# A change to a kernel

A Trainium2 kernel in Tile for eight cores. Each change is traced through the code before it is run; then its result is given, and at the end why.

## The inputs

From the reference program:

~~~python
D_MODEL = 1024
BATCH = 1
SEQ = 512
DEPTH = 1
EPS = 1e-6
SSM_EXPAND = 2
D_INNER = SSM_EXPAND * D_MODEL
SSM_HEAD_DIM = 64
N_SSM_HEADS = D_INNER // SSM_HEAD_DIM
N_SSM_GROUPS = 4
D_STATE = 128
SSM_CONV = 4
SSM_CHUNK = 128
CONV_DIM = D_INNER + 2 * N_SSM_GROUPS * D_STATE
D_SC = D_MODEL
SC_CONV = 3
N_ATT_HEADS = 16
ATT_HEAD_DIM = 64
ATT_V_DIM = 64
Q_LORA = 384
KV_LORA = 256
N_IDX_HEADS = 8
D_IDX = 64
TOPK_MAX = 256
Q_BLOCK = 128
ATT_SCALE = ATT_HEAD_DIM ** -0.5
IDX_SCALE = (N_IDX_HEADS * D_IDX) ** -0.5
N_EXPERT_GROUPS = 4
EXPERTS_PER_GROUP = 4
N_EXPERTS = N_EXPERT_GROUPS * EXPERTS_PER_GROUP
D_EXPERT = 512
TOP_K_EXPERTS = 2
SPLIT_SIZES = (D_INNER, CONV_DIM, N_SSM_HEADS,
               D_SC, D_SC, D_SC,
               Q_LORA, KV_LORA, D_IDX, N_IDX_HEADS,
               D_MODEL, D_MODEL, D_MODEL)
SPLIT_POINTS = tuple(int(v) for v in np.cumsum(SPLIT_SIZES)[:-1])
N_IN = int(sum(SPLIT_SIZES))
F32 = jnp.float32
~~~

The reference program's inputs, by name, type and shape, before any split over the cores:

~~~text
x: bfloat16 [1, 512, 1024]
norm1_g: bfloat16 [1, 1024]
w_in: bfloat16 [1, 1024, 12008]
ssm_conv_w: bfloat16 [1, 4, 3072]
ssm_conv_b: bfloat16 [1, 3072]
ssm_dt_bias: bfloat16 [1, 32]
ssm_a_log: bfloat16 [1, 32]
ssm_d: bfloat16 [1, 32]
ssm_norm_g: bfloat16 [1, 2048]
ssm_w_out: bfloat16 [1, 2048, 1024]
sc_conv_w: bfloat16 [1, 3, 1024]
sc_w_out: bfloat16 [1, 1024, 1024]
att_q_norm_g: bfloat16 [1, 384]
att_kv_norm_g: bfloat16 [1, 256]
idx_k_norm_g: bfloat16 [1, 64]
att_w_uq: bfloat16 [1, 384, 16, 64]
idx_w_q: bfloat16 [1, 384, 8, 64]
att_w_uk: bfloat16 [1, 16, 64, 256]
att_w_uv: bfloat16 [1, 16, 256, 64]
att_w_out: bfloat16 [1, 1024, 1024]
mix_w_out: bfloat16 [1, 1024, 1024]
norm2_g: bfloat16 [1, 1024]
moe_w_group: bfloat16 [1, 1024, 4]
moe_b_group: bfloat16 [1, 4]
moe_w_expert: bfloat16 [1, 1024, 16]
moe_b_expert: bfloat16 [1, 16]
moe_w_gate: bfloat16 [1, 16, 1024, 512]
moe_w_up: bfloat16 [1, 16, 1024, 512]
moe_w_down: bfloat16 [1, 16, 512, 1024]
final_norm_g: bfloat16 [1024]
~~~

## The kernel

This version passes the check below. Parts that the changes do not touch are left out, as marked.

~~~python
from concourse import mybir
import concourse.bass as bass
from concourse.masks import make_identity
AF = mybir.ActivationFunctionType
ALU = mybir.AluOpType
AX = mybir.AxisListType
bf = mybir.dt.bfloat16
f16 = mybir.dt.float16
f32 = mybir.dt.float32
G = [list(range(8))]
ALL = ("core_a", "core_b", "hbm")
EPS = 1e-6
DBG = None
def input_shard_spec():
    return {
        "sc_conv_w": (None, None, ALL),
        "ssm_d": (None, ALL),
        "moe_w_gate": (None, ALL, None, None),
        "moe_w_up": (None, ALL, None, None),
        "moe_w_down": (None, ALL, None, None),
    }
def kernel(tc, ins, outs):
# ... lines 23 to 25 left out
    V, S, P, T, D = nc.vector, nc.scalar, nc.gpsimd, nc.tensor, nc.sync
    W = ins["w_in"]
    def dbg(name, ap):
        if DBG is None:
            return
        t = nc.dram_tensor(name, list(ap.shape), ap.dtype)
        DBG[name] = 1
        D.dma_start(out=t[tuple(slice(None) for _ in ap.shape)], in_=ap)
    def exchange(dst, src, **kw):
        with tc.collective(replica_groups=G, shared_outs=[dst], sems=1) as cc:
            (recv,) = cc.sems
            inc = cc.remote_dma_broadcast_einops(dst, src, remote_sem=recv, **kw)
            cc.wait_inc(recv, inc, acquire=[dst])
    with tc.sbuf_pool(name="ov", bufs=1) as ov, tc.sbuf_pool(name="sb", bufs=1) as pool, \
            tc.sbuf_pool(name="wk", bufs=2) as wk, tc.psum_pool(name="ps", bufs=4) as pp, tc.manual_schedule(engines={mybir.EngineType.SP, mybir.EngineType.Pool}):
        def psum(tag, dt=f32, n=512):
            return pp.tile([128, n], dt, name="ps_" + tag, tag=tag, bufs=dict(p=3, l=2, t=2, o=1)[tag])
        def psa(dt=f32, n=512, tag="p"):
            return psum(tag, dt, n)
        def psb(dt=f32, n=512):
            return psum("l", dt, n)
        def sb(shape, dt, name, tag=None):
            if isinstance(tag, int):
                return ov.tile(shape, dt, name=name, offset=tag)
            return pool.tile(shape, dt, name=name, tag=tag or name)
        def tmpf(shape=(128, 512), dt=f32):
            return wk.tile(list(shape), dt, name="tmpf", tag="tmpf", bufs=6)
        def urgent():
            g = tc.high_priority()
            g.__enter__()
            return lambda: g.__exit__(None, None, None)
        def after(dma, ins):
            tc.add_manual_dep(dma.ins, ins.ins.name, mybir.DependencyInfo(
                mybir.DependencyClass.Sync, mybir.DependencyReason.DATA), reason="bulk load behind an exchange")
        x_own = sb([64, 1024], bf, "x_own")
        D.dma_start(out=x_own[:], in_=ins["x"][0, bass.ds(pid * 64, 64), :])
# ... lines 62 to 67 left out
        D.dma_start(out=wlat[:, :, 712:744], in_=W[0, :, 5120:5152].rearrange("(k p) n -> p k n", p=128))
        hi, lo = slice(64, 128), slice(0, 64)
        def wcols(t, at, off, n, step):
            return D.dma_start(out=t[:, :, at:at + n],
                        in_=W[0, :, bass.ds(step + off, n)].rearrange("(k p) n -> p k n", p=128))
        gq = sb([64, 384], bf, "gq")
        D.dma_start(out=gq[:], in_=ins["att_q_norm_g"][0:1, :].to_broadcast([64, 384]))
        gkv = sb([128, 384], bf, "gkv")
        D.dma_start(out=gkv[hi, 0:256], in_=ins["att_kv_norm_g"][0:1, :].to_broadcast([64, 256]))
        D.dma_start(out=gkv[hi, 256:320], in_=ins["idx_k_norm_g"][0:1, :].to_broadcast([64, 64]))
        D.dma_start(out=gkv[hi, 320:352], in_=ins["ssm_dt_bias"][0:1, :].to_broadcast([64, 32]))
        D.dma_start(out=gkv[hi, 352:384], in_=ins["ssm_a_log"][0:1, :].to_broadcast([64, 32]))
# ... lines 80 to 99 left out
        def rstd(dst, ss, inv, n, np_=slice(0, 128)):
            V.tensor_scalar(out=dst, in0=ss, scalar1=inv, scalar2=EPS, op0=ALU.mult, op1=ALU.add)
            P.tensor_tensor(out=dst, in0=dst, in1=mhalf[np_].to_broadcast([np_.stop - np_.start, n]), op=ALU.pow)
# ... lines 103 to 116 left out
        def send(n, dst, src, **kw):
            inc = cc.remote_dma_broadcast_einops(dst, src, remote_sem=cc.sems[n], **kw)
            cc.wait_inc(cc.sems[n], inc, acquire=[dst])
# ... lines 120 to 225 left out
        after(D.dma_start(out=wqi[:], in_=ins["idx_w_q"][0].rearrange("(k p) h d -> p k (h d)", p=128)), gate_h)
        after(wcols(wS, 256, 4096, 128, (pid // 2) * 128), gate_h)
        wuq = sb([128, 3, 1024], bf, "wuq", 14976)
        after(D.dma_start(out=wuq[:], in_=ins["att_w_uq"][0].rearrange("(k p) h d -> p k (h d)", p=128)), gate_kv)
        after(wcols(wS, 384, 4608, 128, (pid // 2) * 128), gate_dd)
        wuk = sb([128, 8, 256], bf, "wuk", 21120)
        D.dma_start(out=wuk[:], in_=ins["att_w_uk"][0].rearrange("(hp two) d r -> (two d) hp r", two=2))
# ... lines 233 to 237 left out
        D.dma_start(out=wuv[:], in_=ins["att_w_uv"][0].rearrange("h (p two) v -> p h (two v)", two=2).rearrange("p h (two v) -> p h two v", two=2))
# ... lines 239 to 249 left out
        D.dma_start(out=wr[:, :, 0:4], in_=ins["moe_w_group"][0].rearrange("(k p) n -> p k n", p=128))
        D.dma_start(out=wr[:, :, 4:20], in_=ins["moe_w_expert"][0].rearrange("(k p) n -> p k n", p=128))
        br = sb([128, 20], bf, "br")
        D.dma_start(out=br[:, 0:4], in_=ins["moe_b_group"][0:1, :].to_broadcast([128, 4]))
        D.dma_start(out=br[:, 4:20], in_=ins["moe_b_expert"][0:1, :].to_broadcast([128, 16]))
        def wfull(src, n, name, at):
            t = sb([128, n, 1024], bf, name, at)
            for j in range(0, n, 2):
                D.dma_start(out=t[:, j:j + 2, :],
                            in_=ins[src][0, j * 128:(j + 2) * 128, :].rearrange("(k p) n -> p k n", p=128))
            return t
        def proj(wt, off, gates=(None, None)):
            ps = psum("p")
            i = 0
            for hl in range(2):
                for k in range(8):
                    m = T.matmul(ps[:], wt[:, k, off:off + 128], hA[:, :, hl, k, :], start=(i == 0), stop=(i == 15))
                    if k == 0 and gates[hl] is not None:
                        after(m, gates[hl])
                    i += 1
            return ps
# ... lines 271 to 283 left out
        def chain(*gens):
            for g in gens:
                yield from g
        def run(g, n=None):
            while n is None or n > 0:
                try:
                    next(g)
                except StopIteration:
                    return
                n = None if n is None else n - 1
        xsT = sb([128, 2, 512], f32, "xsT", 135168)
        BT = sb([128, 512], f32, "BT")
        CT = sb([128, 512], f32, "CT")
# ... lines 297 to 352 left out
        def topk():
            cur = score
            for r in range(16):
                with tc.high_priority():
                    V.max(out=top[:, r * 8:(r + 1) * 8], in_=cur[:])
                yield
                if r < 15:
                    with tc.high_priority():
                        V.match_replace(out=work[:], in_to_replace=top[:, r * 8:(r + 1) * 8], in_values=cur[:], imm_value=-3e38)
                    cur = work
                    yield
        tk_gen = topk()
        def weave(a, b):
            for _ in b:
                run(a, 1)
# ... lines 368 to 383 left out
        def q_lat(rt, par_):
            pl_ = psum("l")
            b0 = par_ * 64
            for hp in range(8):
                for hl in range(2):
                    T.matmul(pl_[:, hp * 64:(hp + 1) * 64], wuk[b0:b0 + 64, hp, rt * 128:(rt + 1) * 128],
                             qs[b0:b0 + 64, hl, hp, :], start=(hl == 0), stop=(hl == 1))
            plv = pl_[:].rearrange("p (a b) -> p a b", a=8)
            S.activation(ql[:, rt, 0, :, par_, :], plv, AF.Copy)
            yield
            V.tensor_tensor(out=ql[:, rt, 1, :, par_, :], in0=plv, in1=ql[:, rt, 0, :, par_, :], op=ALU.subtract)
            yield
# ... lines 396 to 422 left out
        def zpart(j, ps):
            th = tmpf()
            S.activation(th[:], ps[:], AF.Tanh, scale=0.5)
            yield
            V.scalar_tensor_tensor(out=zs[:, j, :], in0=th[:], scalar=1.0, in1=ps[:], op0=ALU.add, op1=ALU.mult)
            yield
        kvt = sb([128, 2, 4, 256], f16, "kvt", 153600)
        def kv_tok():
            for hl in range(2):
                pt = psum("t", f16, 1024)
                for kt in range(4):
                    for rt in range(2):
                        for b in range(2):
                            T.transpose(pt[b * 64:b * 64 + 64, kt * 256 + rt * 128:kt * 256 + rt * 128 + 128],
                                        kvA[:, 2 * kt + b, 2 + 2 * hl + rt, :], id16[:])
                S.activation(kvt[:, hl].rearrange("p a b -> p (a b)"), pt[:], AF.Copy)
                yield
# ... lines 440 to 480 left out
        def selw(idn, a):
            return (id232 if idn is id32 else id216)[:, a].rearrange("p a b -> p (a b)")
# ... lines 483 to 529 left out
        def side():
# ... lines 531 to 570 left out
                psv = ps[:, 0:256].rearrange("p (a b) -> p a b", a=4)
                if c == 0:
                    V.tensor_copy(st[:, 0], psv)
                else:
                    V.tensor_tensor(out=st[:, c], in0=st[:, c - 1],
                                    in1=dend[:, c, :].unsqueeze(2).to_broadcast([128, 4, 64]), op=ALU.mult)
                    V.tensor_tensor(out=st[:, c], in0=st[:, c], in1=psv, op=ALU.add)
            yield
            def decay(h):
                dec = ov.tile([128, 512], f32, name="dec%d" % h, offset=81920 + (h % 2) * 4096)
                Cd = ov.tile([128, 512], f32, name="Cd%d" % h, offset=81920 + (h % 2) * 4096 + 2048)
                ps = psum("p")
                for c in range(4):
                    T.matmul(ps[:, c * 128:(c + 1) * 128], ddk[:, c, 4 + h:5 + h].to_broadcast([128, 128]), tri[:],
                             start=True, stop=True)
                for c in range(4):
                    V.tensor_scalar(out=dec[:, c * 128:(c + 1) * 128], in0=ps[:, c * 128:(c + 1) * 128],
                                    scalar1=cs[:, c, h:h + 1], scalar2=0.0, op0=ALU.subtract, op1=ALU.min)
                S.activation(dec[:], dec[:], AF.Exp)
                P.tensor_tensor(out=dec[:], in0=dec[:], in1=cbm[:].rearrange("p a b -> p (a b)"), op=ALU.mult)
                S.activation(Cd[:], ps[:], AF.Exp)
                P.tensor_tensor(out=Cd[:], in0=Cd[:], in1=CT[:], op=ALU.mult)
                return dec, Cd
            for j in range(2):
                dcs = []
                for h2 in range(2):
                    dcs.append(decay(2 * j + h2))
                    yield
                    yield
                ps = psum("p")
                for c in range(4):
                    cs_ = slice(c * 128, (c + 1) * 128)
                    for h2 in range(2):
                        T.matmul(ps[h2 * 64:h2 * 64 + 64, cs_], xdt[:, c, 2 * j + h2, :], dcs[h2][0][:, cs_],
                                 start=True, stop=(c == 0), skip_group_check=True)
                    if c > 0:
                        for h2 in range(2):
                            T.matmul(ps[h2 * 64:h2 * 64 + 64, cs_], st[:, c - 1, 2 * j + h2, :], dcs[h2][1][:, cs_],
                                     start=False, stop=True, skip_group_check=True)
                yt = tmpf()
                V.scalar_tensor_tensor(out=yt[:], in0=xsT[:, j, :], scalar=dskip[:, j:j + 1], in1=ps[:],
                                       op0=ALU.mult, op1=ALU.add)
                V.scalar_tensor_tensor(out=ygs[:, :, j, :], in0=yt[:].rearrange("p (s t) -> p s t", s=8), scalar=0.5,
                                       in1=zs[:, j, :].rearrange("p (s t) -> p s t", s=8), op0=ALU.mult, op1=ALU.mult)
                yield
            exchange(ygA[:], ygs[:], rearrange="R p S a f -> S p R a f")
            exchange(uA[:], us[:], rearrange="R p S f -> S p R f")
            yield "X"
            done = urgent()
            ygf = ygA[:].rearrange("p r a t -> p (r a) t")
            sq = sb([128, 16, 64], f32, "sq", 81920)
            done_at["sq"] = S.activation(sq[:], ygf, AF.Square)
            ygn = sb([128, 16, 64], f32, "ygn", 135168)
            P.tensor_tensor(out=ygn[:], in0=ygf, in1=par[:, 23:39].unsqueeze(2).to_broadcast([128, 16, 64]), op=ALU.mult)
            sq4 = sb([128, 4, 64], f32, "sq4")
            V.tensor_reduce(out=sq4[:], in_=sq[:].rearrange("p (g k) t -> p g t k", g=4), axis=AX.X, op=ALU.add)
            pg = psum("p", f32, 4)
            for g in range(4):
                T.matmul(pg[0:64, g:g + 1], sq4[:, g, :], ones32[:, 0:1], start=True, stop=True, skip_group_check=True)
            ssg = sb([64, 4], f32, "ssg")
            V.tensor_scalar(out=ssg[:], in0=pg[0:64, 0:4], scalar1=1.0 / 512, scalar2=EPS, op0=ALU.mult, op1=ALU.add)
            P.tensor_tensor(out=ssg[:], in0=ssg[:], in1=mhalf[0:64].to_broadcast([64, 4]), op=ALU.pow)
            done()
            yield
            done = urgent()
            dg = sb([64, 4, 64], f32, "dg")
            done_at["dg"] = V.tensor_tensor(out=dg[:], in0=id32[0:64, 0:64].unsqueeze(1).to_broadcast([64, 4, 64]),
                            in1=ssg[:].unsqueeze(2).to_broadcast([64, 4, 64]), op=ALU.mult)
            pg = psum("p", f32, 256)
            T.matmul(pg[:, 0:256], ones32[0:64, :], dg[:].rearrange("p a b -> p (a b)"), start=True, stop=True)
            V.tensor_tensor(out=ygn[:].rearrange("p (g k) t -> p g k t", g=4), in0=ygn[:].rearrange("p (g k) t -> p g k t", g=4),
                            in1=pg[:, 0:256].rearrange("p (g t) -> p g t", g=4).unsqueeze(2).to_broadcast([128, 4, 4, 64]), op=ALU.mult)
            done()
            yield
            with tc.high_priority():
                yg2 = split(ygn[:], "yg2", 139264)
            yield
            rY = tmpf([128, 8, 64])
            for _ in outproj(wso, lambda k: yg2[:, :, k, :], 16, "pp", rY):
                yield
            V.scalar_tensor_tensor(out=mg[:], in0=gA[:, :, 0, :], scalar=1.0, in1=rY[:],
                                   op0=ALU.add, op1=ALU.mult)
            yield
        def gates():
            for n in range(3):
                ps = proj(wX, 384 + n * 128)
                S.activation(gs_[:, :, n, :], ps[:].rearrange("p (s t) -> p s t", s=8), AF.Tanh, scale=0.5)
                if n == 2:
                    exchange(gA[:], gs_[:], rearrange="R p S a f -> S p R a f")
                yield
        def short_conv():
            rU = tmpf([128, 8, 64])
            u2 = split(uA[:], "u2", 86016, done_at)
            yield
            yield from outproj(wco, lambda k: u2[:, :, k, :], 8, "pp", rU)
            V.scalar_tensor_tensor(out=rU[:], in0=gA[:, :, 1, :], scalar=1.0, in1=rU[:],
                                   op0=ALU.add, op1=ALU.mult)
            V.tensor_tensor(out=mg[:], in0=mg[:], in1=rU[:], op=ALU.add)
            yield
        def split(src, name, tag, ops={}):
            t = sb([128, 2] + list(src.shape[1:]), f16, name, tag)
            ops["hi"] = S.activation(t[:, 0], src, AF.Copy)
            ops["lo"] = V.tensor_tensor(out=t[:, 1], in0=src, in1=t[:, 0], op=ALU.subtract)
            return t
        def outproj(w, rhs, n, banks, res, ops={}):
            pss = [psum(t) for t in banks]
            for dt in range(8):
                at = dt % 4 * 128
                for k in range(n):
                    ops[dt] = T.matmul(pss[dt // 4][:, at:at + 128], w[:, k, dt * 128:(dt + 1) * 128], rhs(k),
                             start=(k == 0), stop=(k == n - 1), skip_group_check=True)
                if dt % 4 == 3:
                    pv = pss[dt // 4][:].rearrange("p (a x t) -> p a x t", a=4, x=2)
                    rv = res[:, dt - 3:dt + 1, :]
                    S.activation(rv, pv[:, :, 1, :], AF.Copy)
                    V.tensor_tensor(out=rv, in0=rv, in1=pv[:, :, 0, :], op=ALU.add)
                if dt % 2:
                    yield
        mg = sb([128, 8, 64], f32, "mg", "x_own")
        po = psum("o")
        def attention():
            def logits(hp):
                pl = psum("l")
                i = 0
                for rt in range(2):
                    for (a, b) in ((0, 0), (0, 1), (1, 0)):
                        T.matmul(pl[:], ql[:, rt, a, hp].rearrange("p a b -> p (a b)"), kvA[:, :, 2 + 2 * b + rt, :],
                                 start=(i == 0), stop=(i == 5))
                        i += 1
                lg = tmpf()
                V.scalar_tensor_tensor(out=lg[:], in0=pl[:], scalar=0.125, in1=mneg[:], op0=ALU.mult, op1=ALU.add)
                mx = wk.tile([128, 1], f32, name="mx", tag="mx", bufs=2)
                V.tensor_reduce(out=mx[:], in_=lg[:], axis=AX.X, op=ALU.max, negate=True)
                sm = wk.tile([128, 1], f32, name="sm", tag="sm", bufs=2)
                S.activation(lg[:], lg[:], AF.Exp, bias=mx[:, 0:1], accum_out=sm[:])
                return lg, sm
            def probs(lg, sm, gate=None, gate_lo=None):
                V.reciprocal(sm[:], sm[:])
                pr = wk.tile([128, 2, 512], f16, name="pr", tag="pr", bufs=2)
                p_hi = S.activation(pr[:, 0], lg[:], AF.Copy, scale=sm[:, 0:1])
                if gate is not None:
                    after(p_hi, gate)
                p_lo = V.scalar_tensor_tensor(out=pr[:, 1], in0=lg[:], scalar=sm[:, 0:1], in1=pr[:, 0], op0=ALU.mult, op1=ALU.subtract)
                if gate_lo is not None:
                    after(p_lo, gate_lo)
                return pr
            def pair(hp, pT):
                ps = psum("t")
                for rt in range(2):
                    i = 0
                    for (a, b) in ((0, 0), (0, 1), (1, 0)):
                        for kt in range(4):
                            m = T.matmul(ps[:, rt * 256:rt * 256 + 256], kvt[:, a, kt, rt::2], pT[:, b, kt, :],
                                     start=(i == 0), stop=(i == 11), skip_group_check=True)
                            i += 1
                psv = ps[:].rearrange("p (r n) -> p r n", r=2)
                ol = tmpf([128, 2, 2, 256], f16)
                S.activation(ol[:, 0], psv, AF.Copy)
                o_lo = V.tensor_tensor(out=ol[:, 1], in0=psv, in1=ol[:, 0], op=ALU.subtract)
                if hp == 5:
                    after(o_lo, done_at["dg"])
                yield 'O%d' % hp
                for h in range(hp * 2 - 2, hp * 2 + 2):
                    pa, c = h % 2, (h % 4) * 64
                    i = 0
                    for hl in range(2):
                        for rt in range(2):
                            m = T.matmul(po[pa * 64:pa * 64 + 64, (h // 2) * 64:(h // 2) * 64 + 64], wuv[:, h, rt, :],
                                     ol[:, hl, rt, c:c + 64], start=(i == 0), stop=(i == 3), skip_group_check=True)
                            i += 1
                yield 'V%d' % hp
            pend = logits(0)
            yield
            for hp in range(8):
                pr = probs(*pend, gate=done_at["sq"] if hp == 5 else None)
                if hp < 7:
                    pend = logits(hp + 1)
                yield 'P%d' % hp
                if hp % 2 == 0 and hp:
                    yield from pair(hp - 1, pT)
                if hp % 2 == 0:
                    pT = ov.tile([128, 2, 4, 256], f16, name="pT%d" % hp, offset=98304 + (hp // 2 % 2) * 4096)
                pt = psum("t", f16, 1024)
                for hl in range(2):
                    for kt in range(4):
                        T.transpose(pt[:, hl * 512 + kt * 128:hl * 512 + (kt + 1) * 128], pr[:, hl, kt * 128:(kt + 1) * 128], id16[:])
                S.activation(pT[:, :, :, (hp % 2) * 128:(hp % 2) * 128 + 128],
                             pt[:].rearrange("p (x a b) -> p x a b", x=2, a=4), AF.Copy)
                yield 'T%d' % hp
            yield from pair(7, pT)
        att = attention()
        sd = side()
        run(att, 1)
        run(sd, 4)
        for at in sd:
            if at == "X":
                break
            run(att, 1)
        wco = wfull("sc_w_out", 8, "wco", 32768)
        gens = dict(a=att, s=sd, u=short_conv(), g=gates())
        for c in "aasaasgagsagaasasasasassuuuuuu":
            run(gens[c], 1)
        for c in "asu":
            run(gens[c])
        wd = sb([128, 2, 4, 1024], bf, "wd", 32768)
        for e in range(2):
            D.dma_start(out=wd[:, e], in_=ins["moe_w_down"][0, e].rearrange("(k p) n -> p k n", p=128))
        wmx = wfull("mix_w_out", 8, "wmx", 65536)
        oT = split(po[:], "oT", 108544)
        tmp2 = tmpf([128, 8, 64])
        mgs = sb([128, 2, 8, 64], f16, "mgs", 106496)
        last_o = outproj(wao, lambda k: oT[:, :, k * 64:(k + 1) * 64], 8, "ll", tmp2, done_at)
        for a in range(2):
            run(last_o, 2)
            d4 = slice(a * 4, a * 4 + 4)
            V.scalar_tensor_tensor(out=tmp2[:, d4], in0=gA[:, d4, 2, :], scalar=1.0, in1=tmp2[:, d4], op0=ALU.add, op1=ALU.mult)
            V.tensor_tensor(out=mg[:, d4], in0=mg[:, d4], in1=tmp2[:, d4], op=ALU.add)
            S.activation(mgs[:, 0, d4], mg[:, d4], AF.Copy, scale=0.5)
            V.scalar_tensor_tensor(out=mgs[:, 1, d4], in0=mg[:, d4], scalar=0.5, in1=mgs[:, 0, d4], op0=ALU.mult, op1=ALU.subtract)
        run(last_o)
        done_at["O"] = done_at[7]
        wgu = sb([128, 2, 2, 8, 512], bf, "wgu", 0)
        for e in range(2):
            D.dma_start(out=wgu[:, 0, e], in_=ins["moe_w_gate"][0, e].rearrange("(k p) n -> p k n", p=128))
            D.dma_start(out=wgu[:, 1, e], in_=ins["moe_w_up"][0, e].rearrange("(k p) n -> p k n", p=128))
        def warm(n, gate):
            ps = psum("o")
            for i in range(n):
                m = T.matmul(ps[:], idb[:], g2[:], start=True, stop=True)
                if i == 0:
                    after(m, gate)
        px = psa()
        i = 0
        for r in range(8):
            for hl in range(2):
                for dh in range(2):
                    T.matmul(px[dh * 64:dh * 64 + 64, :], mgs[:, hl, r, :], wmx[:, r, dh * 512:(dh + 1) * 512],
                             start=(i == 0), stop=(i == 15), skip_group_check=True)
                i += 1
        x2 = sb([128, 512], f32, "x2", 98304)
        V.tensor_tensor(out=x2[:], in0=x2own[:], in1=px[:], op=ALU.add)
        dbg("d_x2", x2[:])
        def rownorm(src, name):
            ss = sb([128, 1], f32, "ss" + name)
            junk = tmpf([128, 1024], f16)
            S.activation(junk[:, 0:512], src, AF.Square, accum_out=ss[:])
            ps = psa(f32, 4)
            for a in range(2):
                T.matmul(ps[:, 0:1], selw(id32, a), ss[:], start=(a == 0), stop=(a == 1))
            rs = sb([128, 1], f32, "rs" + name)
            V.tensor_copy(rs[:], ps[:, 0:1])
            rstd(rs[:], rs[:], 1.0 / 1024, 1)
            return rs
        rs2 = rownorm(x2[:], "2")
        h2 = sb([128, 512], f32, "h2", "CT")
        V.scalar_tensor_tensor(out=h2[:], in0=x2[:], scalar=rs2[:, 0:1], in1=g2[:], op0=ALU.mult, op1=ALU.mult)
        h2s = sb([128, 2, 512], f16, "h2s", "cbm")
        V.tensor_copy(h2s[:, 0, :], h2[:])
        V.tensor_tensor(out=h2s[:, 1, :], in0=h2[:], in1=h2s[:, 0, :], op=ALU.subtract)
        h2T = sb([128, 2, 4, 2, 64], f16, "h2T", "BT")
        for hl in range(2):
            pt = psa(f16, 512)
            for j in range(4):
                T.transpose(pt[:, j * 128:(j + 1) * 128], h2s[:, hl, j * 128:(j + 1) * 128], id16[:])
            V.tensor_copy(h2T[:, hl].rearrange("p a b c -> p (a b c)"), pt[:])
        h2A = sb([128, 8, 512], f16, "h2A", 49152)
        cA = sb([128, 8, 16], f32, "cA")
        mcoll = tc.collective(replica_groups=G, shared_outs=[h2A[:], cA[:]], sems=2)
        mcc = mcoll.__enter__()
        inc_ = mcc.remote_dma_broadcast_einops(h2A[:], h2s[:, 0, :], remote_sem=mcc.sems[0], repeat="R p f -> S p R f")
        mcc.wait_inc(mcc.sems[0], inc_, acquire=[h2A[:]])
        ps = psum("t", f32, 20)
        i = 0
        for hl in range(2):
            for j in range(4):
                for dh in range(2):
                    for b0 in (0, 64):
                        pe_r = T.matmul(ps[b0:b0 + 64, 0:20], h2T[:, hl, j, dh, :], wr[:, dh * 4 + j, :],
                                 start=(i == 0), stop=(i == 15), skip_group_check=True)
                    i += 1
        warm(13, pe_r)
        lr = sb([128, 20], f32, "lr")
        V.tensor_tensor(out=lr[:], in0=ps[:, 0:20], in1=br[:], op=ALU.add)
        ngm = sb([128, 1], f32, "ngm")
        V.tensor_reduce(out=ngm[:], in_=lr[:, 0:4], axis=AX.X, op=ALU.max, negate=True)
        ge = sb([128, 4], f32, "ge")
        gs = sb([128, 1], f32, "gs")
        S.activation(ge[:], lr[:, 0:4], AF.Exp, bias=ngm[:, 0:1], accum_out=gs[:])
        goff = sb([128, 4], f32, "goff")
        V.tensor_scalar(out=goff[:], in0=lr[:, 0:4], scalar1=ngm[:, 0:1], scalar2=0.0, op0=ALU.add, op1=ALU.is_ge)
        V.tensor_scalar(out=goff[:], in0=goff[:], scalar1=1e30, scalar2=-1e30, op0=ALU.mult, op1=ALU.add)
        el = sb([128, 16], f32, "el")
        V.tensor_tensor(out=el[:].rearrange("p (a b) -> p a b", a=4),
                        in0=lr[:, 4:20].rearrange("p (a b) -> p a b", a=4),
                        in1=goff[:].unsqueeze(2).to_broadcast([128, 4, 4]), op=ALU.add)
        t8 = sb([128, 8], f32, "t8")
        V.max(out=t8[:], in_=el[:])
        nm1 = sb([128, 1], f32, "nm1")
        V.tensor_scalar(out=nm1[:], in0=t8[:, 0:1], scalar1=-1.0, scalar2=None, op0=ALU.mult)
        ee = sb([128, 16], f32, "ee")
        S.activation(ee[:], el[:], AF.Exp, bias=nm1[:, 0:1])
        e2 = sb([128, 1], f32, "e2")
        S.activation(e2[:], t8[:, 1:2], AF.Exp, bias=nm1[:, 0:1])
        V.tensor_scalar(out=e2[:], in0=e2[:], scalar1=1.0, scalar2=gs[:, 0:1], op0=ALU.add, op1=ALU.mult)
        V.reciprocal(e2[:], e2[:])
        V.tensor_scalar(out=ee[:], in0=ee[:], scalar1=e2[:, 0:1], scalar2=None, op0=ALU.mult)
        comb = sb([128, 16], f32, "comb")
        V.scalar_tensor_tensor(out=comb[:], in0=el[:], scalar=t8[:, 1:2], in1=ee[:], op0=ALU.is_ge, op1=ALU.mult)
        dbg("d_comb", comb[0:64, :])
        inc_ = mcc.remote_dma_broadcast_einops(cA[:], comb[:], remote_sem=mcc.sems[1], repeat="R p f -> S p R f")
        mcc.wait_inc(mcc.sems[1], inc_, acquire=[cA[:]])
        mcoll.__exit__(None, None, None)
        tris = sb([64, 2, 64], f32, "tris")
        V.tensor_tensor(out=tris[:], in0=tri[0:64, 0:64].unsqueeze(1).to_broadcast([64, 2, 64]),
                        in1=id32[0:64, 0:64].unsqueeze(1).to_broadcast([64, 2, 64]), op=ALU.subtract)
        c2 = sb([128, 2, 8], f32, "c2")
        V.tensor_copy(c2[:], cA[:, :, bass.ds(pid * 2, 2)].rearrange("p r e -> p e r"))
        m2 = sb([128, 2, 8], f32, "m2")
        V.tensor_scalar(out=m2[:], in0=c2[:], scalar1=0.0, scalar2=None, op0=ALU.is_gt)
        ps = psum("t", f32, 32)
        T.matmul(ps[:, 0:16], tris[:].rearrange("p a b -> p (a b)"), m2[0:64].rearrange("p a b -> p (a b)"), start=True, stop=True)
        pe_m = T.matmul(ps[:, 16:32], ones32[0:64, :], m2[0:64].rearrange("p a b -> p (a b)"), start=True, stop=True)
        warm(7, pe_m)
        pre = sb([128, 2, 2, 8], f32, "pre")
        V.tensor_copy(pre[:].rearrange("p a b c -> p (a b c)"), ps[:, 0:32])
        c16 = sb([128, 2, 8], f16, "c16")
        S.activation(c16[:], c2[:], AF.Copy)
        inc = sb([128, 2, 8], f32, "inc")
        for e in range(2):
            V.tensor_tensor_scan(out=inc[:, e], data0=pre[:, 1, e], data1=pre[:, 1, e], initial=0.0, op0=ALU.add, op1=ALU.bypass)
        slot = sb([128, 2, 8], f32, "slot")
        V.tensor_tensor(out=slot[:], in0=inc[:], in1=pre[:, 1], op=ALU.subtract)
        V.tensor_tensor(out=slot[:], in0=slot[:], in1=pre[:, 0], op=ALU.add)
        V.scalar_tensor_tensor(out=slot[:], in0=m2[:], scalar=-1024.0, in1=slot[:], op0=ALU.mult, op1=ALU.add)
        cnt = sb([1, 1], mybir.dt.int32, "cnt")
        V.tensor_tensor(out=cnt[:], in0=inc[0:1, 0, 7:8], in1=inc[0:1, 1, 7:8], op=ALU.max)
        oh = sb([128, 8, 2, 128], f16, "oh", 81920)
        ohT = sb([128, 2, 512], f16, "ohT", 63488)
        gT = sb([128, 8, 2, 128], f16, "gT", 57344)
        hid = sb([128, 2, 4, 128], bf, "hid", 61440)
        y = sb([128, 2, 1024], f16, "y", 139264)
        gts = sb([128, 2], f32, "gts")
        mo = sb([128, 8, 512], bf, "mo", 106496)
        def experts(p):
            if p:
                V.tensor_scalar(out=slot[:], in0=slot[:], scalar1=-128.0, scalar2=None, op0=ALU.add)
            for r in range(8):
                for e in range(2):
                    V.tensor_scalar(out=oh[:, r, e, :], in0=iota[:], scalar1=slot[:, e, r:r + 1], scalar2=None, op0=ALU.is_equal)
            pgs = [psum(t) for t in ("p", "p", "l", "l")]
            for r in range(8):
                for j in range(4):
                    for dh in range(2):
                        k = dh * 4 + j
                        T.matmul(pgs[k // 2][:, (k % 2) * 256:(k % 2) * 256 + 256], h2A[dh * 64:dh * 64 + 64, r, j * 128:(j + 1) * 128],
                                 oh[dh * 64:dh * 64 + 64, r].rearrange("p a b -> p (a b)"), start=(r == 0 and k % 2 == 0), stop=(r == 7),
                                 skip_group_check=True)
            for q in range(4):
                dst = gT[:, 2 * q:2 * q + 2].rearrange("p a b c -> p (a b c)")
                if q % 2:
                    V.tensor_copy(dst, pgs[q][:])
                else:
                    S.activation(dst, pgs[q][:], AF.Copy)
            pt = psum("t", f16, 1024)
            for e in range(2):
                for r in range(8):
                    T.transpose(pt[:, e * 512 + r * 64:e * 512 + r * 64 + 64], oh[0:64, r, e, :], id16[0:64, 0:64])
            pc = psum("t", f32, 2)
            for e in range(2):
                for r in range(8):
                    T.matmul(pc[:, e:e + 1], oh[0:64, r, e, :], c16[0:64, e, r:r + 1], start=(r == 0), stop=(r == 7))
            V.tensor_copy(gts[:], pc[:, 0:2])
            S.activation(ohT[:].rearrange("p a b -> p (a b)"), pt[:], AF.Copy)
            for e in range(2):
                pg = psum("p")
                pu = psum("p")
                for i, pd in enumerate((pg, pu)):
                    for m in range(4):
                        for k in range(8):
                            T.matmul(pd[:, m * 128:(m + 1) * 128], wgu[:, i, e, k, m * 128:(m + 1) * 128], gT[:, k, e, :],
                                     start=(k == 0), stop=(k == 7))
                s1 = tmpf()
                S.activation(s1[:], pg[:], AF.Silu)
                V.tensor_tensor(out=hid[:, e].rearrange("p a b -> p (a b)"), in0=s1[:], in1=pu[:], op=ALU.mult)
            for e in range(2):
                for h in range(2):
                    ps = psum("l")
                    for k in range(4):
                        T.matmul(ps[:], hid[:, e, k, :], wd[:, e, k, h * 512:(h + 1) * 512], start=(k == 0), stop=(k == 3))
                    dst = y[:, e, h * 512:(h + 1) * 512]
                    if h:
                        V.tensor_scalar(out=dst, in0=ps[:], scalar1=gts[:, e:e + 1], scalar2=None, op0=ALU.mult)
                    else:
                        S.activation(dst, ps[:], AF.Copy, scale=gts[:, e:e + 1])
            for to in range(8):
                ps = psum("p")
                for e in range(2):
                    for dh in range(2):
                        pe_y = T.matmul(ps[dh * 64:dh * 64 + 64, :], ohT[:, e, to * 64:(to + 1) * 64],
                                        y[:, e, dh * 512:(dh + 1) * 512], start=(e == 0), stop=(e == 1), skip_group_check=True)
                dst = mo[:, to, :]
                src = ps[:]
                if p:
                    V.tensor_tensor(out=dst, in0=dst, in1=src, op=ALU.add)
                elif to % 2:
                    S.activation(dst, src, AF.Copy)
                else:
                    V.tensor_copy(dst, src)
            return pe_y
        pe_y = experts(0)
        count = nc.values_load(cnt[0:1, 0:1], min_val=0, max_val=512)
        with tc.If(count > 128):
            with tc.For_i(1, 4):
                experts(1)
        moA = sb([128, 8, 512], bf, "moA", 90112)
        exchange(moA[:], mo[:], rearrange="R p S f -> S p R f")
        warm(6, pe_y)
        px = psa()
        for r in range(8):
            T.matmul(px[:], idb[:], moA[:, r, :], start=(r == 0), stop=(r == 7))
        x3 = sb([128, 512], f32, "x3", 126976)
        V.tensor_tensor(out=x3[:], in0=x2[:], in1=px[:], op=ALU.add)
        rs3 = rownorm(x3[:], "3")
        yo = sb([128, 512], bf, "yo", "T1")
        yA = sb([128, 2, 8, 256], bf, "yA", 114688)
        last = tc.collective(replica_groups=G, shared_outs=[yA[:]], sems=2)
# ... lines 997 to 1009 left out
~~~

## The check

Each version is built for the chip and then run in the instruction-level simulator with its race detector on. The run must end, and the outputs must be finite and agree with the reference within bounds. A version can fail by a data race, a semaphore race, a deadlock, NaN or inf, wrong values, a read of memory that it has not written, or a refusal by the build. The simulator fills memory that was never written with NaN and refuses most reads of bytes that still belong to an earlier tile. Tile gives a tile its slot at its first write; tiles of one tag take their slots in the order in which the code first writes them, while other ready work may be reordered; a deadlock over slots is found when the kernel is built.

## Change 1, to the kernel above

~~~diff
--- before.py
+++ after.py
@@ -768,13 +768,11 @@
             run(att, 1)
         wco = wfull("sc_w_out", 8, "wco", 32768)
         gens = dict(a=att, s=sd, u=short_conv(), g=gates())
-        for c in "aasaasgagsagaasasasasassuuuuuu":
+        for c in "aasaagagsagsaasasasasuuuuuu":
             run(gens[c], 1)
         for c in "asu":
             run(gens[c])
         wd = sb([128, 2, 4, 1024], bf, "wd", 32768)
-        for e in range(2):
-            D.dma_start(out=wd[:, e], in_=ins["moe_w_down"][0, e].rearrange("(k p) n -> p k n", p=128))
         wmx = wfull("mix_w_out", 8, "wmx", 65536)
         oT = split(po[:], "oT", 108544)
         tmp2 = tmpf([128, 8, 64])
@@ -793,6 +791,8 @@
         for e in range(2):
             D.dma_start(out=wgu[:, 0, e], in_=ins["moe_w_gate"][0, e].rearrange("(k p) n -> p k n", p=128))
             D.dma_start(out=wgu[:, 1, e], in_=ins["moe_w_up"][0, e].rearrange("(k p) n -> p k n", p=128))
+        for e in range(2):
+            D.dma_start(out=wd[:, e], in_=ins["moe_w_down"][0, e].rearrange("(k p) n -> p k n", p=128))
         def warm(n, gate):
             ps = psum("o")
             for i in range(n):
~~~

### Trace

1. The hunks in order.
   - The schedule string goes from "aasaasgagsagaasasasasassuuuuuu" to "aasaagagsagsaasasasasuuuuuu". It orders the trace of `att`, `sd`, `short_conv` and `gates`, so it touches tags "p", "l", "t", "tmpf", the tiles `mg`, `rY`, `rU`, `gA`, and the `done_at` entries.
   - The two `moe_w_down` loads into `wd` (offset 32768) leave their place after `wd = sb(...)`.
   - The same loads reappear after the `wgu` loads, on the SP queue.

2. Letter counts. Old: a 12, s 9, g 3, u 6. New, letter by letter: a a s1 a a g a g s2 a g s3 a a s4 a s5 a s6 a s7 u1..u6, so a 11, s 7, g 3, u 6. Generators are finished afterwards by `for c in "asu"`, in the order att, side, short_conv.

3. Are the `done_at` keys set before attention uses them? `done_at["sq"]` is set in s1, after two a's as before. `done_at["dg"]` is set in s2, now after five a's instead of four. `probs` for hp 5 reads "sq", and `pair(5, pT)` reads "dg" three a's later (P5, T5, P6, O5). Since the old order needs P5 no earlier than the third a, O5 is the sixth or later, and "dg" exists by then. This closes on the yield names.

4. Does the third g still come before readers of `gA`? The third g traces `exchange(gA[:], gs_[:], ...)`. Readers are the `mg` line of `side`, the end of `short_conv`, and the `tmp2` line. All are traced after the third g, which sits before s3. Closed.

5. How far does `side` get with seven steps? The loop over `sd` breaks at "X", so s1 starts after `yield "X"`.
   - s1: `sq`, `ygn`, `ssg`, then yield.
   - s2: `dg` and the scaling of `ygn`, then yield.
   - s3: `yg2 = split(...)`, then yield.
   - s4 to s7: `outproj(wso, ..., "pp", rY)`, which yields when `dt % 2` is true: dt 1, 3, 5, 7.
   - s8 would run `V.scalar_tensor_tensor(out=mg[:], in0=gA[:, :, 0, :], ..., in1=rY[:], ...)`.
   
   The old string had nine s, so s8 preceded the u's. The new string stops at s7, with `rY` complete and `mg` unwritten.

6. What do six u's reach? u1 traces `split(uA[:], "u2", 86016, done_at)`. u2 to u5 are the four yields of `outproj(wco, ...)`. u6 continues with the `rU` gate and `V.tensor_tensor(out=mg[:], in0=mg[:], in1=rU[:], op=ALU.add)`. That operand `in0=mg[:]` is read at this point.

7. Who wrote `mg` before u6? `mg = sb([128, 8, 64], f32, "mg", "x_own")` only names a tile in the slot of tag "x_own". The printed writers are the s8 line, the u6 line, and the `tmp2` loop after all generators finish. The omitted lines of `side` lie before "X" and `mg` gets its value from `rY`, so no printed line fills it earlier. u6 is therefore the first write of the tile and at the same time reads it: 8 x 64 fp32 = 2048 bytes per partition, whose slot last belonged to the tag's earlier tile `x_own` ([64, 1024] bf16, partitions 0 to 63), with partitions 64 to 127 not written by that tile.

8. Can the scheduler put s8 first? s8 is traced after u6, in `run(gens["s"])`, and it writes what u6 reads and writes, so the dependency holds u6 first. Even with a readable value, s8 then overwrites `mg` with the SSM part alone, and the short convolution term would be lost.

9. The PSUM "p" tag: both banks of the side `outproj` are evacuated by dt 7 within s7, so the u `outproj` can take its two of three slots. `rY` now lives through the u's and the rest of attention among six "tmpf" slots. From P5 on attention adds only `lg` for hp 6 and 7 and two `ol`, plus `rU`: five. No cycle is shown by the printed lines.

10. The moved `wd` loads: [128, 2, 4, 1024] bf16 is 16384 bytes, 32768 to 49152. `wgu` is 32768 bytes at 0, and `h2A` starts at 49152, so nothing overlaps. The previous owner `wco` (also 16384 bytes) is read last in `short_conv`, already traced. The first reader of `wd` is in `experts`, later. Closed; the move only delays the load.

11. Weighing. The one certain fault is u6 reading `mg` before any write of that tile, on every schedule. The lost addend would follow as wrong values, but the illegal read is met first. The forecast is a read of unwritten or foreign bytes.

Verdict before the run: it reads memory that it has not written, or goes out of bounds (chance of passing: 3 in 100).

### Result

The version read memory that it had not written, or went out of bounds.

~~~text
concourse.bass_interp.WorkerFailure: Worker process crashed during simulation: 1 (exit code 1), 3 (exit code 1), 4 (exit code 1), 5 (exit code 1), 6 (exit code 1), 8 (exit code 1)
Worker 1 raised RuntimeError: Attempt to read data for sbuf tensor mg_1007 (id: 114) accessed memory that's potentially conflicting with
- x_own_115 (line 50, id: 6)
(The other workers' errors are in this exception's `raised`, and on stderr.)
~~~

## Trying a fix

Step 7 found this fault: `mg_1007` is the tile that u6 reads before any write, and `x_own_115` is the tag's earlier tile. The seven-s string sets it off. A repair must trace the eighth s before u6; placed before u1, it also frees `rY` earlier.

~~~diff
--- before.py
+++ after.py
@@ -769,5 +769,5 @@
         wco = wfull("sc_w_out", 8, "wco", 32768)
         gens = dict(a=att, s=sd, u=short_conv(), g=gates())
-        for c in "aasaagagsagsaasasasasuuuuuu":
+        for c in "aasaagagsagsaasasasassuuuuuu":
             run(gens[c], 1)
         for c in "asu":
~~~

The eighth s writes all of `mg` from `rY`, and u6 then adds the short convolution to it. The later s only ends the generator. From s4 to s8 the order is the old one, so "p" and "tmpf" gain no pressure. The remaining risk is a slot cycle or race from the earlier g steps or the late `wd` loads, which the first fault may have hidden; it looks small. Chance of passing: 90 in 100.

The patched version passed the check.

The run confirms that the eighth s before u1 cures the fault, with the earlier g steps and the late `wd` loads in place; neither was run alone, nor was the patched version run on a chip. It gives up all three steps that the change took from the string. Placing that s just before u6 would also put the write first, but this was not run.

## Why change 1 failed

A tile's first write has to be traced before any read of it, because dependencies follow the order of the trace and the slot still holds the earlier tile's bytes. The message and the code show this. Before the change the string had nine s, so s8 wrote `mg` before the u's.

By the code a chip would be harmed too (not run): the add takes stale bytes, and s8, traced later, overwrites its whole result, so the stale bytes go and the short convolution term is lost with them.

The trace in hindsight. Steps 5 to 7 hold and decided it. Recounted: old string 12 a, 9 s, 3 g, 6 u; failing string 11 a, 7 s, 3 g, 6 u; patched version 12 a, 9 s, 3 g, 6 u. The ninth s of the old string only ended `side`. The sizes 2048, 16384 and 32768 bytes hold.

Step 8's lost term is a second effect of the same order; the patched version does not have it, since s8 precedes u6. The passing run settles step 10's moved loads and, for its own string, steps 3 and 4. Step 9's slot count rests partly on left-out lines, because the yields of `side` before "X" fix where attention stands; the run shows no slot deadlock in the patched order.

To carry over. When a string that interleaves generators is shortened or reordered, count each generator's yields up to the first write of a shared tile, and check that this step still precedes every read of it by another generator, a read-modify-write included.
